# A change to a kernel

A Trainium2 kernel in Tile for eight cores. Each change is traced through the code before it is run; then its result is given, and at the end why.

## The inputs

From the reference program:

~~~python
D_MODEL = 1024
BATCH = 1
SEQ = 512
DEPTH = 1
N_HEADS_A = 8
HEAD_DIM = 64
WIDTH_A = N_HEADS_A * HEAD_DIM
KV_RANK = 128
IDX_HEADS = 8
IDX_DIM = 64
TOPK_MAX = 256
N_HEADS_B = 8
WIDTH_B = N_HEADS_B * HEAD_DIM
BLOCK_Q = 128
N_BUCKETS = 32
MAX_EXACT = N_BUCKETS // 2
MAX_DISTANCE = 128
ATTN_SCALE = HEAD_DIM ** -0.5
IDX_SCALE = (IDX_HEADS ** -0.5) * (IDX_DIM ** -0.5)
N_GROUPS = 4
EXPERTS_PER_GROUP = 8
N_EXPERTS = N_GROUPS * EXPERTS_PER_GROUP
D_EXPERT = 256
TOP_K_INNER = 2
PLE_DIM = 256
EPS = 1e-6
_COLS = [
    ("q_a", WIDTH_A),
    ("c_kv", KV_RANK),
    ("q_idx", IDX_HEADS * IDX_DIM),
    ("k_idx", IDX_DIM),
    ("w_idx", IDX_HEADS),
    ("qkv_b", 3 * WIDTH_B),
    ("gate_a", D_MODEL),
    ("gate_b", D_MODEL),
]
IN_COLS = sum(c for _, c in _COLS)
kernel_name = "hybrid_dsa_stickbreak_hmoe_block"
_drawn_inputs = setup_float32
def setup_float32(seed: int = 0) -> dict:
    key = jax.random.key(0)
    ks = jax.random.split(key, 24)
    f32 = jnp.float32
    def nrm(k, shape, fan_in):
        return jax.random.normal(k, shape, f32) * (fan_in ** -0.5)
    def gain(k, shape):
        return 1.0 + 0.05 * jax.random.normal(k, shape, f32)
    return {
        "x": jax.random.normal(ks[0], (BATCH, SEQ, D_MODEL), f32),
        "p": jax.random.normal(ks[1], (DEPTH, BATCH, SEQ, PLE_DIM), f32),
        "attn_norm": gain(ks[2], (DEPTH, D_MODEL)),
        "w_in": nrm(ks[3], (DEPTH, D_MODEL, IN_COLS), D_MODEL),
        "kv_norm": gain(ks[4], (DEPTH, KV_RANK)),
        "w_uk": nrm(ks[5], (DEPTH, N_HEADS_A, KV_RANK, HEAD_DIM), KV_RANK),
        "w_uv": nrm(ks[6], (DEPTH, N_HEADS_A, KV_RANK, HEAD_DIM), KV_RANK),
        "rel_bias": 0.5 * jax.random.normal(ks[7], (N_BUCKETS, N_HEADS_A), f32),
        "w_branch_a": nrm(ks[8], (DEPTH, WIDTH_A, D_MODEL), WIDTH_A),
        "w_branch_b": nrm(ks[9], (DEPTH, WIDTH_B, D_MODEL), WIDTH_B),
        "w_out": nrm(ks[10], (DEPTH, D_MODEL, D_MODEL), D_MODEL),
        "ffn_norm": gain(ks[11], (DEPTH, D_MODEL)),
        "w_r1": nrm(ks[12], (DEPTH, D_MODEL, N_GROUPS), D_MODEL),
        "b_r1": 0.01 * jax.random.normal(ks[13], (DEPTH, N_GROUPS), f32),
        "w_r2": nrm(ks[14], (DEPTH, N_GROUPS, D_MODEL, EXPERTS_PER_GROUP), D_MODEL),
        "b_r2": 0.01 * jax.random.normal(ks[15], (DEPTH, N_GROUPS, EXPERTS_PER_GROUP), f32),
        "w_gate": nrm(ks[16], (DEPTH, N_EXPERTS, D_MODEL, D_EXPERT), D_MODEL),
        "w_up": nrm(ks[17], (DEPTH, N_EXPERTS, D_MODEL, D_EXPERT), D_MODEL),
        "w_down": nrm(ks[18], (DEPTH, N_EXPERTS, D_EXPERT, D_MODEL), D_EXPERT),
        "ple_norm": gain(ks[19], (DEPTH, D_MODEL)),
        "w_ple_gate": nrm(ks[20], (DEPTH, D_MODEL, D_MODEL), D_MODEL),
        "w_ple": nrm(ks[21], (DEPTH, PLE_DIM, D_MODEL), PLE_DIM),
        "final_norm": gain(ks[22], (D_MODEL,)),
    }
def setup_float32(seed=0):
    import zlib
    import numpy as np
    out = dict(_drawn_inputs(seed))
    spreads = {}
    factors = {'kv_norm': 3.131, 'b_r1': 8.0, 'b_r2': 6.96, 'ple_norm': 18.36}
    for name, (base, spread) in spreads.items():
        noise = np.random.default_rng([zlib.crc32(name.encode()), seed]).standard_normal(out[name].shape)
        drawn = base * np.exp(spread * noise) if base else spread * noise
        out[name] = jnp.asarray(drawn.astype(out[name].dtype))
    for name, factor in factors.items():
        out[name] = (out[name] * factor).astype(out[name].dtype)
    return out
def setup_inputs():
    return {k: jnp.asarray(v).astype(jnp.bfloat16) for k, v in setup_float32(0).items()}
~~~

## The kernel

This version passes the check below. Parts that the changes do not touch are left out, as marked.

~~~python
import math
import ml_dtypes
import numpy as np
import concourse.bass as bass
from concourse import mybir
from concourse.bass import AP
from concourse.libnrt import PhysicalAddress, get_dma_mask_from_physical, logical_to_physical_core_id
F32, BF, F16 = mybir.dt.float32, mybir.dt.bfloat16, mybir.dt.float16
ALU, ACTF, AX = mybir.AluOpType, mybir.ActivationFunctionType, mybir.AxisListType
CHIP = [list(range(8))]
EPS = 1e-6
BIG = 1e30
FAR = 2.0**100
class Exchanges:
    def __init__(self, tc, bufs, stream):
        self.tc, self.names = tc, list(bufs)
        self.ctx = tc.collective(replica_groups=CHIP, shared_outs=list(bufs.values()), sems=len(bufs), stream=stream)
        self.cc = self.ctx.__enter__()
    def _send(self, name, dst, src, **pattern):
        sem = self.cc.sems[self.names.index(name)]
        inc = self.cc.remote_dma_broadcast_einops(dst, src, remote_sem=sem, **pattern)
        self.cc.wait_inc(sem, inc, acquire=[dst])
    def gather(self, name, dst, src, pattern="R p f -> S p R f"):
        self._send(name, dst, src, repeat=pattern)
    def scatter(self, name, dst, src):
        self._send(name, dst, src, rearrange="R P S F -> S P R F")
    def to_first(self, waits, pieces):
        for arm in self.tc.SwitchCoreId([mybir.EngineType.Pool]):
            rank, node = arm.logical % 8, arm.node_id_4
            chip = [logical_to_physical_core_id(arm.logical - rank + r, node, trn_type="TRN2") for r in range(8)]
            masks = [get_dma_mask_from_physical(core, chip[0]) for core in chip]
            pa = PhysicalAddress.from_phys(chip[0], node_id=node)
            def wait(name, n, dst):
                if rank == 0:
                    self.cc.wait_inc(self.cc.sems[self.names.index(name)], n * sum(bin(m).count("1") for m in masks), acquire=[dst])
            for w in waits[:-1]:
                wait(*w)
            for name, slots, src in pieces:
                self.cc.remote_dma(
                    slots(rank), src, remote_sem=self.cc.sems[self.names.index(name)], pid=pa.pnc, routing_id=pa.rid,
                    dma_engine_mask=masks[rank],
                )
            for w in waits[-1:]:
                wait(*w)
    def close(self):
        self.ctx.__exit__(None, None, None)
def input_shard_spec():
    return {}
def _bucket(d):
    if d < 16:
        return max(d, 0)
    return min(31, 16 + int(math.log(d / 16) / math.log(8.0) * 16 + 1e-9))
SHARE = {}
for _group in (
    "wbb wpg", "sgx x1q", "wac wd", "wg wple", "hta ym", "rel3 xT", "kta selT0", "rw x1", "widx yr",
    "hl x3", "hg az0 oex x1p", "junk az1 sg3", "sp0 ple", "r2n selTx", "rel1 x1g thx", "tb hidx", "pown hidTx", "qt ybm", "qlo yam", "kb h2", "qb y", "s1 junk4", "hh x3g", "wuk h3", "cta th0",
    "ct th1", "cmask pT3", "sp1 hid0", "rel2 hid1", "vt pT2", "wqkv oe0", "x2 sgo xp", "wba sel", "wout xg", "ukt selT1",
):
    for _name in _group.split():
        SHARE[_name] = _group.split()[0]
class Packer:
    def __init__(self):
        self.cols, self.at, self.n = [], {}, 0
    def add(self, name, a):
        full = np.zeros((128, a.shape[1]), np.float32)
        full[: a.shape[0]] = a
        self.at[name] = (self.n, a.shape[1])
        self.cols.append(full)
        self.n += a.shape[1]
    def array(self, dtype):
        return np.concatenate(self.cols, 1).astype(dtype)
def _tables():
    p = np.arange(128)
    ce, cb, cf = Packer(), Packer(), Packer()
    ce.add("ident", np.eye(128))
    cb.add("negtri", -(p[:, None] >= p[None, :]).astype(np.float32))
    cb.add("negone", -np.ones((128, 128)))
    for i in (1, 2, 3):
        for seg in (0, 1):
            if i == 1 and seg == 1:
                continue
            m = np.zeros((128, 128))
            for j in range(16):
                m[64 * seg + 16 * (i - 1) + j, 8 * j + np.arange(8)] = 1
            cb.add("rsel%d%d" % (i, seg), m)
    cb.add("iota", np.tile(np.arange(128) + 1, (128, 1)))
    q = p % 64
    cb.add("tri64", (q[:, None] < q[None, :]).astype(np.float32))
    cb.add("one64", np.ones((128, 128)))
    cf.add("neghalf", -0.5 * np.ones((128, 8)))
    cf.add("ident32", np.eye(128))
    cf.add("jmask", (p[:, None] % 16 == np.arange(16)[None, :]).astype(np.float32))
    cf.add("bi", (q[:, None] // 16 == np.arange(4)[None, :]).astype(np.float32))
    cf.add("ones", np.ones((128, 128)))
    cf.add("pair", (q[:, None] == q[None, :]).astype(np.float32))
    cf.add("quad", (p[:, None] % 32 == p[None, :] % 32).astype(np.float32))
    key = np.arange(256)
    cm = np.full((8, 112, 256), -BIG, np.float32)
    neg0 = np.zeros((8, 128, 128), np.float32)
    for c in range(8):
        for i in (1, 2, 3):
            for seg in (0, 1):
                if i == 1 and seg == 1:
                    continue
                for j in range(16):
                    k = key + 256 * seg
                    cm[c, 64 * seg + 16 * (i - 1) + j] = np.where(k <= 128 * i + 16 * c + j, -1e-30 * k, -BIG)
        neg0[c] = np.where(np.arange(128)[None, :] <= 16 * c + p[:, None] // 8, 0.0, -BIG)
    oh = np.zeros((32, 384), np.float32)
    for v in range(384):
        d = 256 - v
        if d >= 0:
            oh[_bucket(d), v] += 1
            oh[31, v] -= 1
    return ce, cb, cf, cm, neg0, oh
def kernel(tc, ins, outs):
    nc = tc.nc
    out = outs[0]
    pool = tc.sbuf_pool(name="sb", bufs=1)
    psum = tc.psum_pool(name="ps", bufs=1)
    with pool as sb, psum as pp, tc.manual_schedule():
        _body(tc, nc, ins, out, sb, pp)
def _body(tc, nc, ins, out, sb, pp):
    V, S, G, T, SP = nc.vector, nc.scalar, nc.gpsimd, nc.tensor, nc.sync
    def st(name, shape, dt=BF):
        return sb.tile(shape, dt, name=name, tag=SHARE.get(name, name))
    def pt(bank, name, shape, dt=F32):
        return pp.tile(shape, dt, name=name, tag="bank%d" % bank)
    def mm(o, l, r, start=True, stop=True):
        T.matmul(o, lhsT=l, rhs=r, start=start, stop=stop)
    BFN = ml_dtypes.bfloat16
    ce_, cb_, cf_, cm_, neg0_, oh_ = _tables()
    cet = nc.inline_tensor(ce_.array(BFN), name="ce_table")
    cbt = nc.inline_tensor(cb_.array(BFN), name="cb_table")
    cft = nc.inline_tensor(cf_.array(np.float32), name="cf_table")
    cmt = nc.inline_tensor(cm_.reshape(896, 256), name="cm_table")
    ngt = nc.inline_tensor(neg0_.reshape(1024, 128).astype(BFN), name="neg0_table")
    oht = nc.inline_tensor(oh_.astype(BFN), name="oh_table")
    ce = st("ce", [128, ce_.n])
    cb = st("cb", [128, cb_.n])
    cf = st("cf", [128, cf_.n], F32)
    def B(name, p0=0, p1=128):
        pk, tile_ = (ce_, ce) if name in ce_.at else (cb_, cb)
        a, n = pk.at[name]
        return tile_[p0:p1, a : a + n]
    n1 = cf_.at["pair"][0]
    def C(name, p0=0, p1=128):
        a, n = cf_.at[name]
        return cf[p0:p1, a : a + n]
    zz = st("zz", [128, 512])
    V.memset(zz[:], 0.0)
    def warm(n, bank=7, cols=512):
        w = pt(bank, "warm", [128, 512])
        for _ in range(n):
            mm(w[:, 0:cols], zz[:, 0:128], zz[:, 0:cols])
    def zero(bank, n):
        mm(bank[:, 0:n], zz[:, 0:128], zz[:, 0:n], True, False)
    def flat(ap):
        return ap.rearrange("p a b -> p (a b)")
    kta = st("kta", [128, 8, 64], F32)
    hta = st("hta", [128, 8, 8, 64])
# ... lines 162 to 165 left out
    ca = st("ca", [128, 8, 4], F32)
    early = Exchanges(tc, {
        "kta": kta[:], "hta": hta[:], "cta": cta[:], "obx": obx[:], "sgx": sgx[:], "h2a0": h2a[:, 0], "ca": ca[:], "h2a1": h2a[:, 1],
    }, "early")
# ... lines 170 to 172 left out
    win = ins["w_in"][0].rearrange("(k p) n -> p k n", p=128)
    SP.dma_start(out=ce[:], in_=cet[:])
    gn = st("gn", [8, 3, 128])
    S.dma_start(out=gn[:, 0], in_=ins["attn_norm"][0].rearrange("(k p) -> k p", p=128))
    SP.dma_start(out=cf[:, 0:n1], in_=cft[:, 0:n1])
    widx = st("widx", [128, 8, 584])
    SP.dma_start(out=widx[:, :, 512:584], in_=win[:, :, 1152:1224])
    pid = SP.partition_id()
    pidS = S.partition_id()
    x2 = st("x2", [64, 1024])
    for i in range(4):
        e, pe = (SP, pid) if i % 2 == 0 else (S, pidS)
        e.dma_start(out=x2[16 * i : 16 * i + 16], in_=xo[bass.ds(pe, 1), i].rearrange("o j d -> (o j) d"))
    cmask = st("cmask", [112, 256], F32)
    SP.dma_start(out=cmask[:], in_=cmt[bass.ds(pid * 112, 112)])
    for q in range(4):
        SP.dma_start(out=widx[:, 2 * q : 2 * q + 2, 0:512], in_=win[:, 2 * q : 2 * q + 2, 640:1152])
    SP.dma_start(out=cf[:, n1:], in_=cft[:, n1:])
    rb = st("rb", [32, 8])
    SP.dma_start(out=rb[:], in_=ins["rel_bias"][:])
    oh = st("oh", [32, 272])
    SP.dma_start(out=oh[:], in_=oht[:, bass.ds(pid * -16 + 112, 272)])
    wqkv = st("wqkv", [128, 8, 3, 64])
    def load_qkv(s):
        SP.dma_start(out=wqkv[:, :, s], in_=win[:, :, bass.ds(pid * 64 + (1224 + 512 * s), 64)])
    load_qkv(0)
    def tick(dst):
        V.tensor_copy(out=dst, in_=zz[0:1, 0:1])
    def after(dst, src):
        G.tensor_copy(out=dst, in_=src)
    def power(dst):
        a, _ = cf_.at["neghalf"]
        G.tensor_tensor(out=dst, in0=dst, in1=cf[0 : dst.shape[0], a : a + dst.shape[1]], op=ALU.pow)
    def rstd(dst, src, n):
        V.tensor_scalar(out=dst, in0=src, scalar1=1.0 / n, scalar2=EPS, op0=ALU.mult, op1=ALU.add)
        power(dst)
    m64 = st("m64", [1, 1], F32)
    G.memset(m64[:], -64.0)
# ... lines 211 to 215 left out
    gcol = st("gcol", [128, 1, 8], F32)
    pg = pt(0, "pg", [128, 8], BF)
    T.transpose(out=pg[:], in_=gn[:, 0], identity=B("ident", 0, 8)[:, 0:8])
    V.tensor_copy(out=gcol[:, 0], in_=pg[:])
    hg = st("hg", [128, 8, 64], F32)
    hl = st("hl", [128, 8, 2, 64])
    px = pt(1, "px", [128, 8, 64], BF)
    for k in range(8):
        T.transpose(out=px[:, k], in_=x2[:, 128 * k : 128 * k + 128], identity=B("ident", 0, 64)[:, 0:64])
# ... lines 225 to 229 left out
    S.activation(out=junk[:], in_=x2[:], func=ACTF.Square, accum_out=ss2[:])
# ... lines 231 to 237 left out
        S.copy(out=hl[:, ks, 0], in_=hg[:, ks])
# ... lines 239 to 249 left out
    S.copy(out=rbc[:], in_=prb[:])
# ... lines 251 to 259 left out
    bd = nc.dram_tensor("bias_rows", [128, 288], BF)
# ... lines 261 to 263 left out
    def project_q(k):
        for m in range(4):
            mm(pq[:, m], widx[:, k, 128 * m : 128 * m + 128], hl[:, k], False, k == 7 and m == 3)
# ... lines 267 to 273 left out
    S.copy(out=qlo[:], in_=pq[:, :, 1])
    G.tensor_copy(out=wqkv[0:1, 0, 1, 0:1], in_=hh[0:1, 0, 0:1])
# ... lines 276 to 282 left out
    G.dma_start(out=r1n[:], in_=ins["w_r1"][0].rearrange("(k p) g -> k p g", p=128))
    G.dma_start(out=r2n[:], in_=ins["w_r2"][0].rearrange("g (k p) e -> (g k) p e", p=128))
    G.dma_start(out=gn[:, 1], in_=ins["ffn_norm"][0].rearrange("(k p) -> k p", p=128))
    G.dma_start(out=gn[:, 2], in_=ins["ple_norm"][0].rearrange("(k p) -> k p", p=128))
    G.dma_start(out=neg0[:], in_=ngt[bass.ds(pidG * 128, 128)])
    G.dma_start(out=brt[:, 0:4], in_=ins["b_r1"][0:1].to_broadcast([128, 4]))
    G.dma_start(out=brn[:], in_=ins["b_r2"].rearrange("o g e -> o (g e)").to_broadcast([128, 32]))
    po_ = ins["p"][0, 0].rearrange("(i c j) d -> c i j d", i=4, c=8)
    G.dma_start(out=pown[:], in_=po_[bass.ds(pidG, 1)].rearrange("o i j d -> (o i) j d"))
# ... lines 292 to 294 left out
    for q in range(4):
        SP.dma_start(out=wac[:, 2 * q : 2 * q + 2], in_=win[:, 2 * q : 2 * q + 2, 0:640])
    wg = st("wg", [128, 8, 256])
    SP.dma_start(out=wg[:], in_=win[:, :, bass.ds(pid * 256 + 2760, 256)])
    gkv = st("gkv", [64, 128])
    SP.dma_start(out=gkv[:], in_=ins["kv_norm"][0:1].to_broadcast([64, 128]))
    SP.dma_start(out=cb[:], in_=cbt[:])
    qt = st("qt", [128, 4, 4, 16], F32)
    V.tensor_tensor(
# ... lines 304 to 311 left out
    def relu_scores(i):
        w = 128 * (i + 1)
        pr = pt(3 - i, "pr", [128, w])
        for e in range(2):
            h = slice(64 * e, 64 * e + 64)
            mm(pr[h], flat(qt[h, i]), ktv[h, 0 : i + 1])
        rels[i] = st("rel%d" % i, [128, w], F32)
        S.activation(out=rels[i][:], in_=pr[:], func=ACTF.Relu)
# ... lines 320 to 339 left out
        for _, seg, sw in [s for s in segs if s[0] == i]:
# ... lines 341 to 345 left out
    S.copy(out=s0[:], in_=psc[:])
    S.copy(out=bs[:], in_=pb[:])
    SP.dma_start(out=AP(bd, 0, [[288, 8], [8 * 288 + 1, 16], [1, 272]]), in_=bs[:].unsqueeze(1).to_broadcast([8, 16, 272]))
    s1 = st("s1", [112, 256], F32)
    top = st("top", [112, 128], F32)
    def topk(a, b, hooks={}):
        for r in range(a, b):
            src = psc if r == 0 else s1
            V.max(out=top[:, 8 * r : 8 * r + 8], in_=src[:])
            if r < 15:
                V.match_replace(out=s1[:], in_to_replace=top[:, 8 * r : 8 * r + 8], in_values=src[:], imm_value=-3e38)
            for dst in hooks.get(r, ()):
                tick(dst)
    wuk = st("wuk", [128, 8, 64])
    wuv = st("wuv", [128, 8, 64])
# ... lines 361 to 372 left out
    for n in range(2):
        SP.dma_start(out=xr[64 * n : 64 * n + 64], in_=x2[:, 512 * n : 512 * n + 512])
    SP.dma_start(out=wuk[:], in_=ins["w_uk"][0].rearrange("h c d -> c h d"))
    SP.dma_start(out=wuv[:], in_=ins["w_uv"][0].rearrange("h c d -> c h d"))
    for q in range(2):
        SP.dma_start(out=wbb[:, 4 * q : 4 * q + 4], in_=wbv[:, 4 * q : 4 * q + 4])
    for q in range(2):
        SP.dma_start(out=wba[:, 2 * q : 2 * q + 2], in_=wav[:, 2 * q : 2 * q + 2])
    SP.dma_start(out=tb[:], in_=AP(bd, 16, [[288, 128], [1, 256]]))
    def load_out(q):
        SP.dma_start(out=wout[:, 2 * q : 2 * q + 2], in_=wov[:, 2 * q : 2 * q + 2])
    for q in range(2):
        load_out(q)
    wgu = st("wgu", [128, 4, 8, 512])
    def load_gu(g, s, half=None, on=None):
        src = ins[("w_gate", "w_up")[s]][0].rearrange("(g c) (k p) f -> c g p k f", c=8, p=128)
        for hf in (0, 1) if half is None else (half,):
            ks = slice(4 * hf, 4 * hf + 4)
            first = wgu[0:1, g, 4 * hf, 256 * s : 256 * s + 1]
            if on is None:
                tick(first)
            else:
                after(first, on)
            SP.dma_start(out=wgu[:, g, ks, 256 * s : 256 * s + 256], in_=src[bass.ds(pid, 1), g, :, ks].rearrange("o p k f -> (o p) k f"))
    hn = hta[:].rearrange("p r k (i j) -> p k i r j", i=4)
    pqk = pt(0, "pqk", [128, 512])
# ... lines 399 to 401 left out
    def project_v(a, b):
        for k in range(a, b):
            mm(pv[:], wqkv[:, k, 2], hn[:, k], k == 0, k == 7)
    qb = st("qb", [64, 512])
    kb = st("kb", [64, 512])
    S.mul(out=qb[:], in_=pqk[0:64], mul=0.125)
    S.copy(out=kb[:], in_=pqk[64:128])
# ... lines 409 to 420 left out
    def gate_columns(s, k0, k1):
        if k0 == 0:
            pgas.append(pt((0, 5)[s], "pga", [128, 8, 64]))
        for k in range(k0, k1):
            mm(pgas[s][:], wg[:, k, 128 * s : 128 * s + 128], hta[:, :, k], k == 0, k == 7)
    gate_columns(0, 0, 8)
    def sp_abs(j):
        S.activation(out=azt[j][:], in_=pz[j][:], func=ACTF.Abs)
    def sp_relu(j):
        S.activation(out=spt[j][:, 0], in_=pz[j][:], func=ACTF.Relu)
    def sp_exp(j):
        S.activation(out=azt[j][:], in_=azt[j][:], func=ACTF.Exp, scale=-1.0)
    def sp_ln(j):
        S.activation(out=spt[j][:, 1], in_=azt[j][:], func=ACTF.Ln, bias=1.0)
        G.affine_select(
            out=spt[j][:, :, 0:128], in_=spt[j][:, :, 0:128], pattern=[[0, 2], [1, 128]], compare_op=ALU.is_gt, fill=0.0, base=0,
            channel_multiplier=-1,
        )
    def cum(j, blocks=None):
        for j2 in blocks or range(3, j - 1, -1):
            o = 128 * (j2 - j)
            for s in range(2):
                T.matmul(
                    pz[j][:, o:], lhsT=B("negtri") if j2 == j else B("negone"), rhs=spt[j2][:, s], start=False,
                    stop=j2 == j and s == 1, skip_group_check=True,
                )
    def sp_out(j):
        at[j] = st("a%d" % j, [128, 512 - 128 * j])
        S.activation(out=at[j][:], in_=pz[j][:], func=ACTF.Exp)
        G.affine_select(
            out=at[j][:, 0:128], in_=at[j][:, 0:128], pattern=[[1, 128]], compare_op=ALU.is_gt, fill=0.0, base=0, channel_multiplier=-1
        )
# ... lines 453 to 457 left out
    cto = st("cto", [128, 64])
    pct = pt(7, "pct", [128, 64], BF)
    sp_abs(3)
    sp_abs(2)
    sp_exp(3)
    sp_relu(3)
    S.activation(out=junk3[:], in_=pc[:], func=ACTF.Square, accum_out=ssc[:])
    G.tensor_scalar(out=rc[:], in0=ssc[:], scalar1=1.0 / 128, scalar2=EPS, op0=ALU.mult, op1=ALU.add)
# ... lines 466 to 469 left out
    S.activation(out=cn0[:], in_=pc[:], func=ACTF.Copy, scale=rc[:])
    G.tensor_tensor(out=cn[:], in0=cn0[:], in1=gkv[:], op=ALU.mult)
    sp_ln(2)
    vt = st("vt", [64, 512])
    S.copy(out=vt[:], in_=pv[:])
# ... lines 475 to 477 left out
    S.copy(out=cto[:], in_=pct[:])
# ... lines 479 to 486 left out
    S.copy(out=qat[:], in_=pqa[:])
    puk = pt(7, "puk", [128, 4, 128], BF)
    for m in range(4):
        T.transpose(out=puk[:, m], in_=flat(wuk[:, 2 * m : 2 * m + 2]), identity=B("ident"))
    pvt = pt(1, "pvt", [128, 4, 64], BF)
    for i in range(4):
        T.transpose(out=pvt[:, i], in_=vt[:, 128 * i : 128 * i + 128], identity=B("ident", 0, 64)[:, 0:64])
# ... lines 494 to 501 left out
    G.tensor_copy(out=ct[:], in_=cta[:].rearrange("p r (i j) -> p i r j", i=4))
    ukt = st("ukt", [128, 4, 128])
    S.copy(out=ukt[:], in_=puk[:])
    vb = st("vb", [128, 4, 64])
    S.copy(out=vb[:], in_=pvt[:])
# ... lines 507 to 510 left out
    for e in range(2):
# ... lines 512 to 514 left out
        pabs.append(pab)
    pcn = pt(7, "pcn", [128, 4, 128], BF)
    for i in range(4):
        T.transpose(out=pcn[:, i], in_=flat(ct[:, i]), identity=B("ident"))
# ... lines 519 to 529 left out
    def gate_tanh(s):
        S.activation(out=sgo[:, :, s], in_=pgas[s][:], func=ACTF.Tanh, scale=0.5)
    def logits(i):
        w = 128 * (i + 1)
        pl = pt((2, 3, 6, 4)[i], "pl%d" % i, [128, w])
        mm(pl[:], flat(qab[:, i]), ct[:, 0 : i + 1].rearrange("p i r j -> p (i r j)"), True, False)
        if i == 0:
            mm(pl[:], B("ident"), tb[:, 128:256], False, False)
            mm(pl[:], B("ident"), neg0[:], False, True)
        else:
            mm(pl[:, w - 256 : w], B("ident"), tb[:], False, False)
        pls[i] = pl
    def masked(i):
        mine = [s for s in segs if s[0] == i]
        for n, (_, seg, sw) in enumerate(mine):
            mm(pls[i][:, 256 * seg : 256 * seg + sw], B("rsel%d%d" % (i, seg), 0, 112), negm[:, 0:sw], False, n == len(mine) - 1)
    prs, sms, nms = {}, {}, {}
    def rowmax(i):
        nms[i] = st("nm%d" % i, [128, 1], F32)
        V.tensor_reduce(out=nms[i][:], in_=pls[i][:], axis=AX.X, op=ALU.max, negate=True)
    def expo(i):
        w = 128 * (i + 1)
        prs[i] = st("p%d" % i, [128, w])
        sms[i] = st("sm%d" % i, [128, 1], F32)
        S.activation(out=prs[i][:], in_=pls[i][:], func=ACTF.Exp, bias=nms[i][:], accum_out=sms[i][:])
    ot = st("ot", [128, 8, 4, 16])
    ptrs, pTs, pots = {}, {}, {}
    def norm(i):
        V.reciprocal(out=sms[i][:], in_=sms[i][:])
        V.tensor_scalar(out=prs[i][:], in0=prs[i][:], scalar1=sms[i][:], scalar2=None, op0=ALU.mult)
    def trans(i):
        if i % 2:
            ptrs[i] = pt((0, 6, 0, 4)[i], "ptr", [128, 7, 128], BF)
        else:
            ptrs[i] = ptrs[i + 1]
        for b in range(i + 1):
            T.transpose(out=ptrs[i][:, b + (0 if i % 2 else i + 2)], in_=prs[i][:, 128 * b : 128 * b + 128], identity=B("ident"))
    def evict(i, copy):
        pTs[i] = st("pT%d" % i, [128, i + 1, 128])
        o = 0 if i % 2 else i + 2
        copy(out=pTs[i][:], in_=ptrs[i][:, o : o + i + 1])
    def values(i):
        if i % 2:
            pots[i // 2] = pt((2, 3)[i // 2], "pot", [128, 2, 16, 8])
        pot = pots[i // 2][:, i % 2]
        for b in range(i + 1):
            mm(flat(pot), cnat[:, b], pTs[i][:, b], b == 0, b == i)
    psm = pt(5, "psm", [128, 432], BF)
    pwr = psm[:, 0:304].rearrange("p (c k) -> p c k", k=8)
    for c in range(2):
# ... lines 580 to 594 left out
    S.copy(out=obs[:], in_=po[:].rearrange("p (i c j) -> p c i j", i=4, c=8))
# ... lines 596 to 600 left out
    S.copy(out=small[:], in_=psm[:])
# ... lines 602 to 632 left out
    for gain, v, n in ((gbc, ins["ffn_norm"][0], 2), (gfin, ins["final_norm"], 4)):
        SP.dma_start(
            out=gain[:], in_=v.rearrange("(n f) -> n f", n=n).unsqueeze(1).to_broadcast([n, 128 // n, 1024 // n]),
        )
    load_gu(1, 0, None, sgo[0:1, 7, 1, 0:1])
    G.tensor_copy(out=brt[:, 4:36].rearrange("p (e g) -> p g e", g=4), in_=brn[:].rearrange("p (g e) -> p g e", g=4))
    G.tensor_scalar(out=brt[:, 36:40], in0=brt[:, 0:4], scalar1=FAR, scalar2=None, op0=ALU.mult)
# ... lines 640 to 642 left out
    G.tensor_scalar(out=wrg[:, :, 36:40], in0=wrg[:, :, 0:4], scalar1=FAR, scalar2=None, op0=ALU.mult)
    pyb = pt(1, "pyb", [128, 8, 64])
    def heads_b(r0, r1_):
        for r in range(r0, r1_):
            for h in range(8):
                mm(pyb[:, r], wbb[:, h, 128 * r : 128 * r + 128], obx[:, h], h == 0, h == 7)
# ... lines 649 to 663 left out
    def branch_b(hf):
        hs = slice(4 * hf, 4 * hf + 4)
        V.scalar_tensor_tensor(out=ybm[:, hs], in0=sgx[:, 8 + 4 * hf : 12 + 4 * hf], scalar=1.0, in1=pyb[:, hs], op0=ALU.add, op1=ALU.mult)
    def merge():
        for r in range(8):
            for n in range(2):
                mm(px1[64 * n : 64 * n + 64], yam[:, r], wout[:, r, 512 * n : 512 * n + 512], r == 0, r == 7)
# ... lines 671 to 711 left out
        S.activation(out=junk4[:, cs], in_=x1[:, cs], func=ACTF.Square, accum_out=r1_ss[:, q : q + 1])
        V.tensor_copy(out=xT[:, 2 * q : 2 * q + 2].rearrange("p m n t -> p m (n t)"), in_=ptx[:])
    x1g = st("x1g", [128, 256], F32)
    G.tensor_tensor(out=x1g[:], in0=x1[:, 256:], in1=gbc[:, 256:], op=ALU.mult)
    for q in range(2):
        mm(pss[:], C("pair"), r1_ss[:, q : q + 1], q == 0, q == 1)
    r1 = st("r1", [128, 1], F32)
    rstd(r1[:], pss[:], 1024)
    h2 = st("h2", [128, 512])
    def gather_h2(q):
        early.gather("h2a%d" % q, h2a[:, q], h2[:, 256 * q : 256 * q + 256])
    V.scalar_tensor_tensor(out=h2[:, 0:256], in0=x1[:, 0:256], scalar=r1[:], in1=gbc[:, 0:256], op0=ALU.mult, op1=ALU.mult)
    gather_h2(0)
    S.activation(out=h2[:, 256:], in_=x1g[:], func=ACTF.Copy, scale=r1[:])
    plg = pt(2, "plg", [128, 40])
    for k in (0, 4, 1, 5, 2, 6, 3, 7):
        for dup in range(2):
            mm(plg[64 * dup : 64 * dup + 64], xT[:, k % 4, k // 4], wrg[:, k], k == 0, k == 7)
    lg = st("lg", [128, 40], F32)
    V.scalar_tensor_tensor(out=lg[:], in0=plg[:], scalar=r1[:], in1=brt[:], op0=ALU.mult, op1=ALU.add)
    ngm = st("ngm", [128, 2], F32)
    V.tensor_reduce(out=ngm[:, 0:1], in_=lg[:, 36:40], axis=AX.X, op=ALU.max, negate=True)
    em = st("em", [128, 4, 8], F32)
    V.scalar_tensor_tensor(
        out=em[:], in0=lg[:, 36:40].unsqueeze(2).to_broadcast([128, 4, 8]), scalar=ngm[:, 0:1],
        in1=lg[:, 4:36].rearrange("p (e g) -> p g e", g=4), op0=ALU.add, op1=ALU.add,
    )
    V.tensor_reduce(out=ngm[:, 1:2], in_=lg[:, 0:4], axis=AX.X, op=ALU.max, negate=True)
    ge = st("ge", [128, 4], F32)
    gs = st("gs", [128, 1], F32)
    S.activation(out=ge[:], in_=lg[:, 0:4], func=ACTF.Exp, bias=ngm[:, 1:2], accum_out=gs[:])
    emf = flat(em[:])
    t8 = st("t8", [128, 8], F32)
    V.max(out=t8[:], in_=emf)
    nb = st("nb", [128, 1], F32)
    V.tensor_scalar(out=nb[:], in0=t8[:, 0:1], scalar1=t8[:, 1:2], scalar2=-0.5, op0=ALU.add, op1=ALU.mult)
    ew = st("ew", [128, 32], F32)
    S.activation(out=ew[:], in_=emf, func=ACTF.Tanh, bias=nb[:])
    V.reciprocal(out=gs[:], in_=gs[:])
    tm = st("tm", [128, 32], F32)
    V.tensor_scalar(out=tm[:], in0=emf, scalar1=t8[:, 1:2], scalar2=gs[:], op0=ALU.is_ge, op1=ALU.mult)
    cm = st("cm", [128, 8, 4], F32)
    V.scalar_tensor_tensor(
        out=cm[:].rearrange("p c g -> p g c"), in0=ew[:].rearrange("p (g c) -> p g c", g=4), scalar=1.0,
        in1=tm[:].rearrange("p (g c) -> p g c", g=4), op0=ALU.add, op1=ALU.mult,
    )
    early.scatter("ca", ca[:], cm[:])
    gather_h2(1)
    early.close()
    for s in range(2):
        load_gu(3, s, None, cm[0:1, 0, 0:1])
    warm(12)
    V.tensor_scalar(out=msk[:, 0:8], in0=ca[:], scalar1=0.0, scalar2=None, op0=ALU.is_gt)
    for g in range(4):
        SP.dma_start(out=wd[:, g], in_=wdv[bass.ds(pid, 1), g].rearrange("o p k f -> (o p) k f"))
    SP.dma_start(out=wple[:], in_=ins["w_ple"][0].rearrange("(k p) n -> p k n", p=128))
    def load_pg(q):
        SP.dma_start(out=wpg[:, 2 * q : 2 * q + 2], in_=wpv[:, 2 * q : 2 * q + 2])
    load_pg(0)
    load_pg(2)
    load_pg(1)
    def count_before():
        ppos = pt(4, "ppos", [128, 9, 4])
        mm(ppos[:], B("tri64", 0, 64), msk[0:64], True, False)
        for r in range(8):
            mm(ppos[:, r + 1 :], B("one64", 0, 64), msk[0:64, r].unsqueeze(1).to_broadcast([64, 8 - r, 4]), False, r == 7)
        return ppos
    def zeroed_pgx():
        pgx = {}
        for kh in range(2):
            for n in range(2):
                pgx[n, kh] = pt((5, 6, 0, 1)[2 * kh + n], "pgx", [128, 2, 256])
                zero(flat(pgx[n, kh][:]), 256)
        return pgx
    def select(slots):
        for r in range(0, 8, 2):
            V.tensor_tensor(
                out=sel[:, r : r + 2].rearrange("p r g s -> p (r g) s"),
                in0=B("iota")[:, 0:64].unsqueeze(1).to_broadcast([128, 8, 64]),
                in1=slots[:, r : r + 2].rearrange("p r g -> p (r g)").unsqueeze(2).to_broadcast([128, 8, 64]),
                op=ALU.is_equal,
            )
    ppos = count_before()
    pgx = zeroed_pgx()
    slot = st("slot", [128, 8, 4], F32)
    V.scalar_tensor_tensor(out=slot[:], in0=ppos[:, 0:8], scalar=1.0, in1=msk[:, 0:8], op0=ALU.add, op1=ALU.mult)
    over, overs, overi = st("over", [1, 4], F32), st("overs", [1, 1], F32), st("overi", [1, 1], mybir.dt.int32)
    S.activation(out=over[:], in_=ppos[0:1, 8], func=ACTF.Relu, bias=m64[:], accum_out=overs[:])
    G.tensor_copy(out=overi[:], in_=overs[:])
    x1q = st("x1q", [128, 2, 256], F32)
    for n in range(2):
        for c in range(2):
            for q in range(2):
                o, i = 32 * (2 * n + c), 64 * n + 32 * q
                S.copy(out=x1q[o : o + 32, q], in_=x1[i : i + 32, 256 * c : 256 * c + 256])
    sel = st("sel", [128, 8, 4, 64])
    select(slot)
    selv = sel[:].rearrange("p r g s -> p r (g s)")
    ctot = st("ctot", [128, 8])
    with nc.allow_low_precision("routing weights feed a bf16 matmul"):
        V.tensor_reduce(out=ctot[:], in_=ca[:], axis=AX.X, op=ALU.add)
    xgy = st("xg", [128, 12, 512])
    xg = xgy[:, 0:4].rearrange("p a b -> p (a b)").rearrange("p (n k s) -> p n k s", n=2, k=4)
    yov = xgy[:, 4:12].rearrange("p a b -> p (a b)").rearrange("p (q r s) -> p q r s", q=2, r=8)
    def gather_tokens(pgx):
        for kh, rs in ((0, range(4)), (1, range(4)), (0, range(4, 8)), (1, range(4, 8))):
            for r in rs:
                for k in range(2):
                    for n in range(2):
                        mm(
                            pgx[n, kh][:, k], h2a[64 * n : 64 * n + 64, kh, r, 128 * k : 128 * k + 128], selv[64 * n : 64 * n + 64, r],
                            False, r == 7 and k == 1,
                        )
            for n in range(2) if r == 7 else ():
                (S.copy if n else V.tensor_copy)(out=xg[:, n, 2 * kh : 2 * kh + 2], in_=pgx[n, kh][:])
    gather_tokens(pgx)
    yr2 = st("yr", [128, 2, 8, 256])
    yall = st("yall", [128, 2, 2, 4, 256])
    G.memset(yall[:], 0.0)
    late = Exchanges(tc, {"yr0": yr2[:, 0], "yr1": yr2[:, 1]}, "late")
    def pair(name, shape, dt=BF):
        return [st(name + "%d" % p, shape, dt) for p in range(2)]
    selTs, cws, ths = pair("selT", [128, 8, 64]), pair("cw", [128, 1], F32), pair("th", [128, 2, 2, 64], F32)
    hids, oes = pair("hid", [128, 2, 2, 64]), pair("oe", [128, 1024])
    def weights_of(p, selT):
        sv = selv[:, :, 128 * p : 128 * p + 128]
        pcw = pt((3, 7)[p], "pcw", [128, 1])
        for r in range(8):
            mm(pcw[:], sv[0:64, r], ctot[0:64, r : r + 1], r == 0, r == 7)
        cw = cws[p]
        V.tensor_scalar(out=cw[:], in0=pcw[:], scalar1=0.25, scalar2=None, op0=ALU.mult)
        pst = pt((4, 6)[p], "pst", [128, 8, 64], BF)
        for r in range(8):
            T.transpose(out=pst[:, r], in_=sv[0:64, r], identity=B("ident", 0, 64)[:, 0:64])
        S.activation(out=selT[:], in_=pst[:], func=ACTF.Copy, scale=cw[:])
    def activate(gate, up, th, hid):
        S.activation(out=th[:], in_=gate, func=ACTF.Tanh, scale=0.5)
        V.scalar_tensor_tensor(out=th[:], in0=th[:], scalar=1.0, in1=gate, op0=ALU.add, op1=ALU.mult)
        V.tensor_tensor(out=hid[:], in0=th[:], in1=up, op=ALU.mult)
    def gate_up(p):
        pgu = pt((2, 5)[p], "pgu", [128, 2, 4, 64])
        zero(pgu[:].rearrange("p e f s -> p (e f s)"), 64)
        for kh in range(2):
            for n in range(2):
                for k in (2 * kh, 2 * kh + 1):
                    for e in range(2):
                        for f in range(4):
                            mm(
                                pgu[:, e, f], wgu[:, 2 * p + e, 4 * n + k, 128 * f : 128 * f + 128],
                                xg[:, n, k, 128 * p + 64 * e : 128 * p + 64 * e + 64], False, (n, k, e, f) == (1, 3, 1, 3),
                            )
        activate(pgu[:, :, 0:2], pgu[:, :, 2:4], ths[p], hids[p])
    def down(p, oe):
        hid = hids[p]
        for n in range(2):
            pdn = pt((0, 1, 3, 4)[2 * p + n], "pdn", [128, 512])
            for f in range(2):
                for e in range(2):
                    mm(pdn[64 * e : 64 * e + 64], hid[:, e, f], wd[:, 2 * p + e, f, 512 * n : 512 * n + 512], f == 0, f == 1)
            for q in range(2):
                (S.copy if n else V.tensor_copy)(out=oe[:, 512 * n + 256 * q : 512 * n + 256 * q + 256], in_=pdn[:, 256 * q : 256 * q + 256])
    def scatter_tokens(py, r, q, p):
        for g in range(4):
            mm(py[32 * g : 32 * g + 32], selTs[p][:, r, 32 * q : 32 * q + 32], oes[p][:, 256 * g : 256 * g + 256], p == 0, p == 1)
    ym2 = st("ym", [128, 2, 8, 256])
    def more_passes():
        selx = flat(sel[:].rearrange("p r g s -> p r (g s)")).rearrange("p (r s) -> p r s", s=128)[:, 0:8]
        xs, xTx = (flat(xgy[:, 2 * a : 2 * a + 2]) for a in range(2))
        selTx, oex = st("selTx", [128, 8, 64]), st("oex", [128, 1024])
        thx, hidx, hidTx = st("thx", [128, 256], F32), st("hidx", [128, 256]), st("hidTx", [128, 256])
        V.tensor_scalar(out=slot[:], in0=slot[:], scalar1=64.0, scalar2=None, op0=ALU.subtract)
        V.memset(ym2[:], 0.0)
        with tc.For_i(0, n_over, 128):
            with tc.For_i(0, 4) as g:
                V.tensor_tensor(
                    out=selx, in0=B("iota").unsqueeze(1).to_broadcast([128, 8, 128]),
                    in1=slot[:, :, bass.ds(g, 1)].to_broadcast([128, 8, 128]), op=ALU.is_equal,
                )
                for n in range(2):
                    hs = slice(64 * n, 64 * n + 64)
                    pxs = pt(5 + n, "pxs", [128, 512])
                    for r in range(8):
                        mm(pxs[:], selx[hs, r], h2a[hs, :, r], r == 0, r == 7)
                    V.tensor_copy(out=xs[:, 512 * n : 512 * n + 512], in_=pxs[:])
                pxt = pt(4, "pxt", [128, 1024], BF)
                for k in range(8):
                    T.transpose(out=pxt[:, 128 * k : 128 * k + 128], in_=xs[:, 128 * k : 128 * k + 128], identity=B("ident"))
                V.tensor_copy(out=xTx, in_=pxt[:])
                pgx_ = pt(2, "pgx_", [128, 512])
                for k in range(8):
                    w = wgu[:, bass.ds(g, 1), k].rearrange("p o c -> p (o c)")
                    mm(pgx_[:], xTx[:, 128 * k : 128 * k + 128], w, k == 0, k == 7)
                activate(pgx_[:, 0:256], pgx_[:, 256:512], thx, hidx)
                pht = pt(3, "pht", [128, 256], BF)
                for f in range(2):
                    T.transpose(out=pht[:, 128 * f : 128 * f + 128], in_=hidx[:, 128 * f : 128 * f + 128], identity=B("ident"))
                V.tensor_copy(out=hidTx[:], in_=pht[:])
                pcw = pt(7, "pcw", [128, 1])
                for r in range(8):
                    mm(pcw[:], selx[0:64, r], ctot[0:64, r : r + 1], r == 0, r == 7)
                V.tensor_scalar(out=cws[0][:], in0=pcw[:], scalar1=0.25, scalar2=None, op0=ALU.mult)
                for n in range(2):
                    pdn = pt(n, "pdn", [128, 512])
                    for f in range(2):
                        w = wd[:, bass.ds(g, 1), f, 512 * n : 512 * n + 512].rearrange("p o c -> p (o c)")
                        mm(pdn[:], hidTx[:, 128 * f : 128 * f + 128], w, f == 0, f == 1)
                    V.tensor_scalar(out=oex[:, 512 * n : 512 * n + 512], in0=pdn[:], scalar1=cws[0][:], scalar2=None, op0=ALU.mult)
                pst = pt(4, "pst", [128, 8, 64], BF)
                for r in range(8):
                    T.transpose(out=pst[:, r], in_=selx[0:64, r], identity=B("ident", 0, 64)[:, 0:64])
                V.tensor_copy(out=selTx[:], in_=pst[:])
                for r in range(8):
                    pyx = pt(5 + r % 2, "pyx", [128, 2, 256])
                    for n in range(2):
                        mm(flat(pyx[64 * n : 64 * n + 64]), selTx[:, r], oex[:, 512 * n : 512 * n + 512])
                    V.tensor_tensor(out=ym2[:, :, r], in0=pyx[:], in1=ym2[:, :, r], op=ALU.add)
            V.tensor_scalar(out=slot[:], in0=slot[:], scalar1=128.0, scalar2=None, op0=ALU.subtract)
        for n in range(2):
            for c in range(2):
                for q in range(2):
                    o, i = 32 * (2 * n + c), 64 * n + 32 * q
                    V.tensor_copy(out=yov[o : o + 32, q], in_=ym2[i : i + 32, c])
    gate_up(0)
    gate_up(1)
    weights_of(0, selTs[0])
    down(0, oes[0])
    n_over = nc.values_load(overi[:], min_val=0, max_val=448, skip_runtime_bounds_check_because="a count of at most 512 tokens, less 64")
    with tc.If(n_over > 0):
        more_passes()
    weights_of(1, selTs[1])
    down(1, oes[1])
    px2 = [pt(5 - q, "px2", [128, 256]) for q in range(2)]
    yrs = [yr2[:, q] for q in range(2)]
    for q in range(2):
        pys = [pt((2, 5, 6, 7, 0, 1, 3, 4)[r], "py", [128, 256]) for r in range(8)]
        for r0 in (0, 4):
            for p in range(2):
                for r in range(r0, r0 + 4):
                    scatter_tokens(pys[r], r, q, p)
            for r in range(r0, r0 + 4):
                (S.copy if r % 2 else V.tensor_copy)(out=ym2[:, q, r], in_=pys[r][:])
        with tc.If(n_over > 0):
            V.tensor_tensor(out=ym2[:, q], in0=ym2[:, q], in1=yov[:, q], op=ALU.add)
        late.scatter("yr%d" % q, yrs[q], ym2[:, q])
    late.close()
    final = Exchanges(tc, {"out%d" % q: yall[:, q] for q in range(2)}, "final")
    after(wpg[0:1, 6, 0:1], ym2[0:1, 1, 7, 0:1])
    load_pg(3)
    ppl = pt(2, "ppl", [128, 2, 256])
    for q in range(2):
        for k in range(2):
            for g in range(4):
                mm(ppl[32 * g : 32 * g + 32, q], pot_[:, k, 32 * q : 32 * q + 32], wple[:, k, 256 * g : 256 * g + 256], k == 0, k == 1)
    ple = st("ple", [128, 2, 256], F32)
    S.mul(out=ple[:], in_=ppl[:], mul=0.5)
    x1p = st("x1p", [128, 2, 256], F32)
    for q in range(2):
        G.tensor_tensor(out=x1p[:, q], in0=x1q[:, q], in1=ple[:, q], op=ALU.add)
    xp = st("xp", [128, 2, 256], F32)
    xb = st("x3g", [128, 2, 256])
    ssq, ss4 = st("ssq", [128, 2], F32), st("ss4", [128, 2], F32)
    r3, r4 = st("r3", [128, 2], F32), st("r4", [128, 2], F32)
    h3 = st("h3", [128, 2, 2, 4, 32])
    sg3 = st("sg3", [128, 2, 256], F32)
    x3 = st("x3", [128, 2, 256], F32)
    y = st("y", [128, 2, 256])
    junkt = junk4[:].rearrange("p (q f) -> p q f", q=2)
    p3s = [pt((7, 0)[q], "p3", [128, 2, 128], BF) for q in range(2)]
    pgts = [pt((6, 3)[q], "pgt", [128, 256]) for q in range(2)]
    psss = [pt((1, 2)[q], "pss3", [128, 2]) for q in range(2)]
    def gather_y(q):
        for r in range(8):
            mm(px2[q][:], B("ident"), yrs[q][:, r], r == 0, r == 7)
    def add_x1(q):
        V.tensor_tensor(out=xb[:, q], in0=px2[q][:], in1=x1q[:, q], op=ALU.add)
        S.activation(out=junkt[:, q], in_=xb[:, q], func=ACTF.Square, accum_out=ssq[:, q : q + 1])
    def add_ple(q):
        V.tensor_tensor(out=xp[:, q], in0=px2[q][:], in1=x1p[:, q], op=ALU.add)
    def turn(q):
        for m in range(2):
            T.transpose(out=p3s[q][:, m], in_=xb[:, q, 128 * m : 128 * m + 128], identity=B("ident"))
    def gain3(q):
        V.tensor_tensor(
            out=h3[:, q], in0=p3s[q][:].rearrange("p m (g t) -> p m g t", g=4),
            in1=wrow[:, 37].rearrange("p (g m) -> p m g", m=2).unsqueeze(3).to_broadcast([128, 2, 4, 32]), op=ALU.mult,
        )
    def norm3(q):
        mm(psss[q][:, 0:1], C("quad"), ssq[:, q : q + 1])
        V.tensor_scalar(out=r3[:, q : q + 1], in0=psss[q][:, 0:1], scalar1=4.0 / 1024, scalar2=4 * EPS, op0=ALU.mult, op1=ALU.add)
        power(r3[:, q : q + 1])
    def gate_y(q, k0, k1):
        for k in range(k0, k1):
            for g in range(4):
                mm(pgts[q][32 * g : 32 * g + 32], h3[:, q, k % 2, k // 2], wpg[:, k, 256 * g : 256 * g + 256], k == 0, k == 7)
    def tanh3(q):
        S.activation(out=sg3[:, q], in_=pgts[q][:], func=ACTF.Tanh, scale=r3[:, q : q + 1])
    def gated(q):
        V.tensor_tensor(out=x3[:, q], in0=sg3[:, q], in1=ple[:, q], op=ALU.mult)
        V.tensor_tensor(out=x3[:, q], in0=x3[:, q], in1=xp[:, q], op=ALU.add)
    def squares4(q):
        S.activation(out=junkt[:, q], in_=x3[:, q], func=ACTF.Square, accum_out=ss4[:, q : q + 1])
    def norm4(q):
        mm(psss[q][:, 1:2], C("quad"), ss4[:, q : q + 1])
        V.tensor_scalar(out=r4[:, q : q + 1], in0=psss[q][:, 1:2], scalar1=1.0 / 1024, scalar2=EPS, op0=ALU.mult, op1=ALU.add)
        power(r4[:, q : q + 1])
        V.tensor_tensor(out=x3[:, q], in0=x3[:, q], in1=gfin[:], op=ALU.mult)
    def finish(q):
        V.tensor_scalar(out=y[:, q], in0=x3[:, q], scalar1=r4[:, q : q + 1], scalar2=None, op0=ALU.mult)
    def sends(q):
        def slots(g, i):
            return lambda rank: yall[16 * rank : 16 * rank + 16, q, i, g]
        return [("out%d" % q, slots(g, i), y[32 * g + 16 * i : 32 * g + 16 * i + 16, q]) for i in range(2) for g in range(4)]
    gather_y(0)
    add_x1(0)
    turn(0)
    add_ple(0)
    gain3(0)
    gather_y(1)
    add_x1(1)
    norm3(0)
    gate_y(0, 0, 6)
    turn(1)
    gate_y(0, 6, 8)
    add_ple(1)
    gain3(1)
    norm3(1)
    gate_y(1, 0, 8)
    tanh3(0)
    gated(0)
    tanh3(1)
    squares4(0)
    gated(1)
    norm4(0)
    squares4(1)
    finish(0)
    final.to_first([], sends(0))
    norm4(1)
    finish(1)
    final.to_first([("out%d" % q, 8, yall[:, q]) for q in range(2)], sends(1))
    final.close()
    ov = out[0].rearrange("(q i p) f -> q p i f", q=2, i=2)
    for q in range(2):
        (S if q else SP).dma_start(out=ov[q], in_=yall[:, q].rearrange("p i g f -> p i (g f)"))
~~~

## The check

Each version is built for the chip and then run in the instruction-level simulator with its race detector on. The run must end, and the outputs must be finite and agree with the reference within bounds. A version can fail by a data race, a semaphore race, a deadlock, NaN or inf, wrong values, a read of memory that it has not written, or a refusal by the build. The simulator fills memory that was never written with NaN and refuses most reads of bytes that still belong to an earlier tile. Tile gives a tile its slot at its first write; tiles of one tag take their slots in the order in which the code first writes them, while other ready work may be reordered; a deadlock over slots is found when the kernel is built.

## Change 1, to the kernel above

~~~diff
--- before.py
+++ after.py
@@ -826,8 +826,7 @@
                 (S.copy if n else V.tensor_copy)(out=xg[:, n, 2 * kh : 2 * kh + 2], in_=pgx[n, kh][:])
     gather_tokens(pgx)
     yr2 = st("yr", [128, 2, 8, 256])
-    yall = st("yall", [128, 2, 2, 4, 256])
-    G.memset(yall[:], 0.0)
+    yall = [nc.dram_tensor("y_rows%d" % q, [256, 1024], BF) for q in range(2)]
     late = Exchanges(tc, {"yr0": yr2[:, 0], "yr1": yr2[:, 1]}, "late")
     def pair(name, shape, dt=BF):
         return [st(name + "%d" % p, shape, dt) for p in range(2)]
@@ -954,7 +953,7 @@
             V.tensor_tensor(out=ym2[:, q], in0=ym2[:, q], in1=yov[:, q], op=ALU.add)
         late.scatter("yr%d" % q, yrs[q], ym2[:, q])
     late.close()
-    final = Exchanges(tc, {"out%d" % q: yall[:, q] for q in range(2)}, "final")
+    final = Exchanges(tc, {"out%d" % q: yall[q][:] for q in range(2)}, "final")
     after(wpg[0:1, 6, 0:1], ym2[0:1, 1, 7, 0:1])
     load_pg(3)
     ppl = pt(2, "ppl", [128, 2, 256])
@@ -1018,9 +1017,8 @@
     def finish(q):
         V.tensor_scalar(out=y[:, q], in0=x3[:, q], scalar1=r4[:, q : q + 1], scalar2=None, op0=ALU.mult)
     def sends(q):
-        def slots(g, i):
-            return lambda rank: yall[16 * rank : 16 * rank + 16, q, i, g]
-        return [("out%d" % q, slots(g, i), y[32 * g + 16 * i : 32 * g + 16 * i + 16, q]) for i in range(2) for g in range(4)]
+        rows = yall[q][:].rearrange("(i r j) (g f) -> r g i j f", i=2, r=8, g=4)
+        return [("out%d" % q, lambda rank: rows[rank], y[:, q])]
     gather_y(0)
     add_x1(0)
     turn(0)
@@ -1047,8 +1045,7 @@
     final.to_first([], sends(0))
     norm4(1)
     finish(1)
-    final.to_first([("out%d" % q, 8, yall[:, q]) for q in range(2)], sends(1))
+    final.to_first([("out%d" % q, 1, yall[q][:]) for q in range(2)], sends(1))
     final.close()
-    ov = out[0].rearrange("(q i p) f -> q p i f", q=2, i=2)
     for q in range(2):
-        (S if q else SP).dma_start(out=ov[q], in_=yall[:, q].rearrange("p i g f -> p i (g f)"))
+        (S if q else SP).dma_start(out=out[0, 256 * q : 256 * q + 256], in_=yall[q][:])
~~~

### Trace

1. The diff, hunk by hunk.
 - Hunk 1: the SBUF tile `yall` [128, 2, 2, 4, 256] and `G.memset(yall[:], 0.0)` go. A list of two DRAM tensors `y_rows0` and `y_rows1`, each [256, 1024] BF, replaces them.
 - Hunk 2: the shared outputs of `final` become `yall[q][:]`, still under `out0` and `out1`.
 - Hunk 3: `sends(q)` returns one piece instead of eight. The source is `y[:, q]`, the destination `rows[rank]`.
 - Hunk 4: the waits use count 1 in place of 8 and acquire the DRAM tensors. `ov` is gone, and the last DMAs copy `yall[q]` into `out[0, 256q : 256q+256]`.

2. Row mapping of hunk 3. `rearrange("(i r j) (g f) -> r g i j f", i=2, r=8, g=4)` on [256, 1024] gives j=16 and f=256, so `rows[rank]` is [4, 2, 16, 256], 32768 elements. The source is 128 partitions of 256, also 32768. Source partition p is 32g + 16i + j, which walks g, then i, then j, like the destination.
 - First trip, rank 0, p=0: row 0, columns 0..255.
 - Middle, rank 3, p = 32*2 + 16*1 + 5 = 85: row 128 + 48 + 5 = 181, columns 512..767.
 - Last, rank 7, p=127: row 128 + 112 + 15 = 255, columns 768..1023.
 The old code put (q, i, g) at partition 16*rank + j, and `ov` sent that to row 256q + 128i + 16*rank + j, column 256g. The two agree, so values land on the right rows.

3. Are a four-dimensional destination and a two-dimensional source legal in one transfer? The old pieces were [16, 256] on both sides. In the printed gain loads, a [n, 128 // n, 1024 // n] source, such as [2, 64, 512], goes into `gain[:]`, and `gbc` is later used as a [128, ...] two-dimensional tile. A DMA with differing dimension counts is therefore accepted there. Each element of `rows[rank]` is named once, and its last dimension is a 512-byte contiguous run. The SBUF side steps partitions only in dim 0, as the Trainium skill (DMA: Bandwidth & Descriptors) demands. The printed lines give no sign of a refusal.

4. Closures. `rows` is local to each call of `sends(q)`, so the lambda made for q=0 keeps `y_rows0` and the one for q=1 keeps `y_rows1`. `slots(rank)` is called inside the arm with that arm's rank. No late binding mixes them.

5. Semaphore counts. `n * sum(bin(m).count("1") for m in masks)` is the wait, and each rank sends with `dma_engine_mask=masks[rank]`. Before, eight sends per rank met n=8; now one send per rank meets n=1. Rank 0 sends to itself too, so all eight masks are in the sum. If each mask held two engines, the old total would be 8*16=128 and the new 1*16=16, matching the sends in both cases. `out0` and `out1` have separate semaphores, so the second round cannot fill the first wait. In the second call, the `out0` wait is `waits[:-1]` and precedes the sends, while the `out1` wait follows them. No cycle appears.

6. Order of the final reads on rank 0. The wait acquires `yall[q][:]`, and the output DMA reads that same tensor afterwards. A DRAM tensor already carries a dependence in this code: `bd` is written by SP and read back into `tb`. The skill page on DMA says the completion count is the order a reader can use, and the wait covers the full count. On rank 0 this read is covered.

7. Source and space. `finish(q)` writes all of `y[:, q]` before `sends(q)` is issued, since x3 and r4 cover 128 partitions. `yall` took 2*2*4*256*2 = 8192 bytes per partition, so SBUF shrinks. No other printed line uses `yall`.

8. What did the removed memset cover? On rank 0 the remote writes fill everything: 8 ranks * 32768 = 262144 = 256 * 1024 elements per q. On rank 0 nothing is missing.

9. Who writes `y_rows0` on rank 5? `to_first` fixes its destination with `PhysicalAddress.from_phys(chip[0], node_id=node)`, so each rank's data goes only to rank 0. No local instruction writes the tensor, and the memset that wrote the old tile on every core is gone. `nc.dram_tensor` has no fill argument here.

10. Who reads it on rank 5? The last loop stands outside `SwitchCoreId` and under no condition on rank, so every core issues `dma_start(out=out[0, 256 * q : 256 * q + 256], in_=yall[q][:])`. On ranks 1 to 7 that reads 512 KiB per q that no instruction wrote. In the old version the same DMA read zeros on those ranks, which `G.memset(yall[:], 0.0)` had put there. The question is whether a later write or a shared tensor closes it: `final` only names the buffers as receivers, and the only sends go to `chip[0]`. Nothing closes it.

11. Form of that failure. Never-written memory is filled with NaN, so the read meets either a refusal of the unwritten bytes or NaN carried into `out` on seven cores. It does not depend on the schedule. A pass would need those ranks' reads and outputs to go unexamined.

12. Weighing. Mapping, counts, closures and the rank 0 order hold. The certain fault is the read of `y_rows0` and `y_rows1` on ranks 1 to 7, where the removed memset was the only writer. The forecast is a read of never-written memory, with NaN in an output as its nearest alternative form.

Verdict before the run: it reads memory that it has not written, or goes out of bounds (chance of passing: 32 in 100).

### Result

The version produced NaN or inf.

~~~text
concourse.bass_interp.WorkerFailure: Worker process crashed during simulation: 2 (exit code 1), 3 (exit code 1), 4 (exit code 1), 5 (exit code 1), 6 (exit code 1), 7 (exit code 1), 8 (exit code 1)
Worker 2 raised bass_rust.NonfiniteError: y_rows0 has 262144 nan elements, 100%
(The other workers' errors are in this exception's `raised`, and on stderr.)
~~~

## Trying a fix

Steps 9 and 10 found it. Workers 2 to 8 are ranks 1 to 7; worker 2 finds all 262144 elements (256 * 1024) of `y_rows0` NaN. Removing `G.memset(yall[:], 0.0)` set it off. Both DRAM tensors need zeros before `final` opens them to senders.

~~~diff
--- before.py
+++ after.py
@@ -828,4 +828,8 @@
     yr2 = st("yr", [128, 2, 8, 256])
     yall = [nc.dram_tensor("y_rows%d" % q, [256, 1024], BF) for q in range(2)]
+    for q in range(2):
+        SP.dma_start(
+            out=yall[q][:].rearrange("(p a) (n f) -> p (a n) f", a=2, n=2), in_=zz[:].unsqueeze(1).to_broadcast([128, 4, 512]),
+        )
     late = Exchanges(tc, {"yr0": yr2[:, 0], "yr1": yr2[:, 1]}, "late")
     def pair(name, shape, dt=BF):
~~~

Each fill writes 128 * 4 * 512 = 262144 zeros from `zz`, so every core's last read finds written bytes. It adds no SBUF and stands where the memset stood, before `final`. The main risk is that `final` does not order a local DRAM write before the remote writes on rank 0, giving a race. Rank 0's DRAM receives and the counts of 1 may also hide a second fault, since worker 1 reported nothing. Chance of passing: 77 in 100.

The patched version passed the check.

The pass confirms that the two zero fills cure the fault, and it bears out the destination patterns, the counts of 1 and the order on rank 0; the patched version was not run on a chip. The fill on rank 0 is redundant, since all its bytes are overwritten. The patch gives up only the change's freedom from a local fill: each core issues two more DMAs. DRAM rows and single pieces stay.

## Why change 1 failed

A buffer that every core reads needs a writer on every core, and a remote write counts only on the core that receives it. The check's own text says that never-written memory is filled with NaN, and the code sends only to `chip[0]`.

In the passing kernel an unconditional output DMA also ran on every core, but `G.memset(yall[:], 0.0)` had written zeros there first.

On a chip rank 0's rows would be complete and the other cores would copy meaningless bytes into their own `out`, which the patched version fills with zeros, so only the checker objects (not run).

The trace in hindsight. The cause was reached in steps 9 and 10. The forecast put a refusal of never-written memory first and NaN as "its nearest alternative form"; the result took the NaN form, so the cause was right and the ranking of its two forms in step 12 was not. Step 11 spoke of "NaN carried into `out`"; the message names `y_rows0`, the source. Recounted, 512 KiB and 8192 bytes stand. The simulation had started, which settles the doubt in step 3 about building; the pass of the patched version bears out steps 2, 5 and 6. Step 3 leans on left-out lines for `gbc`.

To carry over. When a buffer is replaced and its memset goes with it, check each core that still reads the buffer unconditionally, and whether remote sends to one core were the only other writers.
